# A change to a kernel

A Trainium2 kernel in Tile for eight cores. Each change is traced through the code before it is run; then its result is given, and at the end why.

## The inputs

From the reference program:

~~~python
D_MODEL = 1024
BATCH = 1
SEQ = 512
DEPTH = 2
N_MIXERS = 2
N_META = 16
N_HEADS = 8
HEAD_DIM = D_MODEL // (2 * N_HEADS)
V_DIM = 2 * HEAD_DIM
CONV_WIDTH = 3
CONV_GROUPS = 8
D_FF = 4 * D_MODEL
Q_BLOCK = 128
RMS_EPS = 1e-6
N_ATTN_LAYERS = (DEPTH + 1) // 2
N_CONV_LAYERS = DEPTH // 2
DEPTH_2 = 1
CHUNK = 64
D_MIX = D_MODEL
D_POOL = D_MIX // 2
POOL_WINDOWS = (2, 4, 8, 16)
N_POOL_GROUPS = len(POOL_WINDOWS)
POOL_GROUP = D_POOL // N_POOL_GROUPS
D_RWKV = D_MIX - D_POOL
RWKV_HEAD = 64
N_RWKV_HEADS = D_RWKV // RWKV_HEAD
DECAY_LORA = 64
AAA_LORA = 64
D_SHIFT = 3 * D_RWKV + DECAY_LORA + AAA_LORA
D_IN = 2 * D_POOL + D_SHIFT + D_RWKV
NORM_EPS = 1e-6
GN_EPS = 64e-5
_drawn_inputs = setup_float32
def setup_float32(seed=0):
    out = dict(first_inputs(seed))
    for name, value in second_inputs(seed + 1).items():
        if name != "x":
            out[name + "_2"] = value
    return out
def setup_float32(seed=0):
    import zlib
    import numpy as np
    out = dict(_drawn_inputs(seed))
    spreads = {}
    factors = {'pool_scale_2': 7.931,
     'a0_2': 6.386,
     'k_k_2': 21.71,
     'k_a_2': 3.415,
     'gn_gain_2': 6.109,
     'gn_bias_2': 28.195}
    for name, (base, spread) in spreads.items():
        noise = np.random.default_rng([zlib.crc32(name.encode()), seed]).standard_normal(out[name].shape)
        drawn = base * np.exp(spread * noise) if base else spread * noise
        out[name] = __import__('jax').numpy.asarray(drawn.astype(out[name].dtype))
    for name, factor in factors.items():
        out[name] = (out[name] * factor).astype(out[name].dtype)
    return out
def setup_inputs():
    return {k: jnp.asarray(v).astype(jnp.bfloat16) for k, v in setup_float32(0).items()}
~~~

## The kernel

This version passes the check below. Parts that the changes do not touch are left out, as marked.

~~~python
import math
import concourse.bass as bass
from concourse import mybir
from concourse.masks import make_identity
BF = mybir.dt.bfloat16
F32 = mybir.dt.float32
U8 = mybir.dt.uint8
AF = mybir.ActivationFunctionType
OP = mybir.AluOpType
AXL = mybir.AxisListType
GROUPS = [list(range(8))]
EPS = 1e-6
GN_EPS = 64e-5
CDEC = math.exp(-0.5)
_ALL = ("core_a", "core_b", "hbm")
def input_shard_spec():
    return {
        "w_up": (None, None, _ALL),
        "w_down": (None, _ALL, None),
    }
def kernel(tc, ins, outs):
    nc = tc.nc
    V, S, G, T, SY = nc.vector, nc.scalar, nc.gpsimd, nc.tensor, nc.sync
    pid = nc.partition_id()
    def after(bi, dep):
        tc.add_manual_dep(bi.ins, dep.ins.name, mybir.DependencyInfo(mybir.DependencyClass.Sync, mybir.DependencyReason.DATA), reason="load gate")
    def bc(ap, shape, axis):
        return ap.unsqueeze(axis).to_broadcast(shape)
    S.preload_act_table_set("natural_log_exp_and_others")
    def nosync(bi, dep):
        tc.add_manual_dep(bi.ins, dep.ins.name, mybir.DependencyInfo(mybir.DependencyClass.NoSync, mybir.DependencyReason.DATA), reason="order")
    def rsq(out, in_, eps, scale=1.0, tmp=None, bias2=None):
        tmp = out if tmp is None else tmp
        n = out.shape[0]
        a = S.activation(out=tmp, in_=in_, func=AF.Ln, bias=eps[0:n], scale=scale)
        if bias2 is None:
            b = S.activation(out=out, in_=tmp, func=AF.Exp, scale=-0.5)
        else:
            b = S.activation(out=out, in_=tmp, func=AF.Exp, scale=-0.5, bias=bias2[0:n])
        return a, b
    with tc.sbuf_pool(name="wts", bufs=1) as W, tc.sbuf_pool(name="per", bufs=1) as P, tc.sbuf_pool(name="rot", bufs=2) as R2:
        win_cm = tc.sbuf_pool(name="win", bufs=1)
        WI = win_cm.__enter__()
        w_in1 = WI.tile([128, 8, 3072], BF, name="w_in1")
        warm = P.tile([128, 128], BF, name="warm")
        V.memset(warm[:], 0.0)
        xt = P.tile([128, 4, 1024], BF, name="xt", tag="ev")
# ... lines 48 to 50 left out
        xm = P.tile([16, 1024], BF, name="xm")
        S.dma_start(out=xm[:], in_=ins["meta_tokens"][:, :])
        wq = P.tile([128, 8, 3, 128], BF, name="wq", tag="dcv")
        for j in range(3):
            SY.dma_start(out=wq[:, :, j, :], in_=ins["w_in"][0, :, bass.ds(pid * 128 + j * 1024, 128)].rearrange("(k p) c -> p k c", p=128))
        vrow = P.tile([128, 128], BF, name="vrow")
        G.memset(vrow[:], 0.0)
        vrow2 = P.tile([128, 128], BF, name="vrow2")
        G.memset(vrow2[:], 0.0)
        S.dma_start(out=vrow[0:64, :], in_=ins["norm_g"].rearrange("l j (k p) -> (l j k) p", p=128))
        S.dma_start(out=vrow[104:105, :], in_=ins["subln_g"][:, :])
        lv = P.tile([128, 256], BF, name="lv")
        S.dma_start(out=lv[:], in_=ins["lambda_params"][0].rearrange("a b -> (a b)").partition_broadcast(128))
        def late_vectors(mm):
# ... lines 65 to 71 left out
            for i, nm in enumerate(["w0_2", "a0_2", "k_k_2", "k_a_2", "r_k_2", "gn_gain_2", "gn_bias_2"]):
                if nm == "r_k_2":
                    src = ins[nm][0].rearrange("h n -> (h n)")[bass.ds(pid * 64, 64)]
                else:
                    src = ins[nm][0, bass.ds(pid * 64, 64)]
                after(SY.dma_start(out=vrow2[108 + i:109 + i, :].rearrange("o (a b) -> o a b", a=2), in_=src.unsqueeze(0).to_broadcast([2, 64]).unsqueeze(0)), mm)
            after(SY.dma_start(out=vrow2[115:116, 0:64], in_=ins["pool_scale_2"][0, bass.ds(pid * 64, 64)].unsqueeze(0)), mm)
        epsc = P.tile([128, 4], F32, name="epsc")
# ... lines 80 to 82 left out
        G.memset(epsc[:, 3:4], 0.0)
        eps1, epsg, ln10, zero1 = epsc[:, 0:1], epsc[:, 1:2], epsc[:, 2:3], epsc[:, 3:4]
        ident = P.tile([128, 128], BF, name="ident")
        make_identity(nc, ident[:])
        onesD = P.tile([128, 128], BF, name="onesD")
        G.memset(onesD[:], 1.0 / 1024)
        ones128 = P.tile([128, 128], BF, name="ones128")
        G.memset(ones128[:], 1.0 / 128)
        slt = P.tile([128, 8], F32, name="slt")
        for h in range(8):
            G.memset(slt[:, h:h + 1], 8.0 * 2.0 ** -(h + 1))
        slope = P.tile([128, 1], F32, name="slope")
        V.tensor_copy(slope[:], slt[:, bass.ds(pid, 1)])
        bt_i = P.tile([128, 528], F32, name="bt_i", tag="part0")
        G.iota(bt_i[:], pattern=[[1, 528]], base=-400, channel_multiplier=-1, allow_small_or_imprecise_dtypes=True)
        bt = P.tile([128, 528], F32, name="bt", tag="part1")
        V.tensor_scalar(out=bt[:], in0=bt_i[:], scalar1=slope[:], scalar2=None, op0=OP.mult)
        B8 = P.tile([128, 528], F32, name="B8", tag="part2")
        G.affine_select(out=B8[:], in_=bt[:], compare_op=OP.is_ge, fill=-1e30, base=400, pattern=[[-1, 528]], channel_multiplier=1)
        B8m = P.tile([2, 16], F32, name="B8m")
        bmi = P.tile([2, 16], F32, name="bmi")
        G.iota(bmi[:], pattern=[[1, 16]], base=-14, channel_multiplier=-1, allow_small_or_imprecise_dtypes=True)
        bmt = P.tile([2, 16], F32, name="bmt")
        V.tensor_scalar(out=bmt[:], in0=bmi[:], scalar1=slope[0:2], scalar2=None, op0=OP.mult)
        lastm = G.affine_select(out=B8m[:], in_=bmt[:], compare_op=OP.is_ge, fill=-1e30, base=14, pattern=[[-1, 16]], channel_multiplier=1)
        def load_sq(src, name, **kw):
            w = W.tile([128, 8, 1024], BF, name=name, tag="wo", bufs=2)
            return w
        hres = P.tile([128, 8, 66], F32, name="hres")
        halo = nc.dram_tensor("halo_rows", [8, 2, 1024], BF)
        nosync(G.dma_start(out=halo[0], in_=ins["meta_tokens"][14:16, :]), lastm)
        nosync(G.dma_start(out=halo[1:8], in_=ins["x"][0, 0:448, :].rearrange("(j t) d -> j t d", t=64)[:, 62:64, :]), lastm)
        xo = P.tile([66, 1024], BF, name="xo", tag="maT")
        nosync(G.dma_start(out=xo[2:66, :], in_=ins["x"][0, bass.ds(pid * 64, 64), :]), lastm)
        G.dma_start(out=xo[0:2, :], in_=halo[bass.ds(pid, 1)].rearrange("o t d -> (o t) d"))
        w_out0 = W.tile([128, 8, 1024], BF, name="w_out0", tag="wo", bufs=2)
        SY.dma_start(out=w_out0[:], in_=ins["w_out"][0].rearrange("(k p) c -> p k c", p=128))
        wup0 = W.tile([128, 8, 512], BF, name="wup0", tag="wup")
        SY.dma_start(out=wup0[:], in_=ins["w_up"][0].rearrange("(k p) c -> p k c", p=128))
        wdn0 = W.tile([128, 4, 1024], BF, name="wdn0", tag="wdn")
        SY.dma_start(out=wdn0[:], in_=ins["w_down"][0].rearrange("(k p) c -> p k c", p=128))
        for q in range(3):
            SY.dma_start(out=w_in1[:, q, :], in_=ins["w_in"][1, q * 128:(q + 1) * 128, :])
        hT = P.tile([128, 8, 528], BF, name="hT", tag="rec")
        QK = P.tile([128, 2, 528], BF, name="QK", tag="part3")
        Vt = [P.tile([128, 128], BF, name=f"Vt{t}") for t in range(4)]
        Vm = P.tile([16, 128], BF, name="Vm")
        ob = P.tile([128, 8, 66], BF, name="ob")
        oall = P.tile([128, 8, 66], BF, name="oall")
        vec = P.tile([128, 128], F32, name="vec")
        gs = P.tile([128, 1], F32, name="gs")
        psA_cm = tc.psum_pool(name="psA", bufs=1)
        PS = psA_cm.__enter__()
        def pst(shape=(128, 512), dt=F32, tag="A", bufs=4, name=None):
            return PS.tile(list(shape), dt, name=name or "pst", tag=tag, bufs=bufs)
        pwm = pst()
        def ballast(n):
            for _ in range(n):
                T.matmul(pwm[:, 0:128], warm[:], warm[:], start=True, stop=True)
        ballast(60)
        pv = pst(dt=BF, shape=(128, 128))
        T.transpose(pv[:], vrow[:], ident[:])
        V.tensor_copy(vec[:], pv[:])
        V.tensor_scalar(out=gs[:], in0=vec[:, 104:105], scalar1=0.8, scalar2=None, op0=OP.mult)
        ballast(22)
        ss = P.tile([128, 5], F32, name="ss")
        V.memset(ss[:], 1024.0)
        rs = P.tile([128, 5], F32, name="rs")
        dgs = {}
        for lo, hi, work in ((0, 2, ((0, 0), (1, 1))), (2, 5, ((2, 1), (4, 0), (3, 0)))):
            for t, on_v in work:
                x, n = (xm, 16) if t == 4 else (xts[t], 128)
                if on_v:
                    junkv = R2.tile([128, 1024], BF, name="junkv")
                    V.tensor_tensor_reduce(out=junkv[0:n], in0=x[0:n, :], in1=x[0:n, :], scale=1.0, scalar=0.0, op0=OP.mult, op1=OP.add, accum_out=ss[0:n, t:t + 1])
                else:
                    junk = R2.tile([128, 1024], BF, name="junk")
                    sq_ = S.activation(out=junk[0:n], in_=x[0:n, :], func=AF.Square, accum_out=ss[0:n, t:t + 1])
            if lo == 2:
                nosync(sq_, rs_exp)
            rs_exp = rsq(rs[:, lo:hi], ss[:, lo:hi], eps1, scale=1.0 / 1024)[1]
            for t in range(lo, hi):
                dg = P.tile([128, 128], BF, name=f"dg{t}")
                lastdg = V.tensor_scalar(out=dg[:], in0=ident[:], scalar1=rs[:, t:t + 1], scalar2=None, op0=OP.mult)
                dgs[t] = dg
        lvv = lv[:].rearrange("p (a b n) -> p a b n", a=2, b=2)
        lpr = P.tile([128, 2, 64], F32, name="lpr")
        l0 = V.tensor_tensor(out=lpr[:], in0=lvv[:, :, 0, :], in1=lvv[:, :, 1, :], op=OP.mult)
        nosync(l0, lastdg)
        lsum = P.tile([128, 2], F32, name="lsum")
        V.tensor_reduce(out=lsum[:], in_=lpr[:], axis=AXL.X, op=OP.add)
        lex = P.tile([128, 2], F32, name="lex")
        S.activation(out=lex[:], in_=lsum[:], func=AF.Exp)
        nlam = P.tile([128, 1], F32, name="nlam")
        V.tensor_scalar(out=nlam[:], in0=lex[:, 1:2], scalar1=lex[:, 0:1], scalar2=-0.2, op0=OP.subtract, op1=OP.add)
        def stageA(x, n, col0, t):
            dg = dgs[t]
            for q in range(2):
                pt = pst()
                for kk in range(4):
                    k = 4 * q + kk
                    T.matmul(pt[:, kk * n:(kk + 1) * n], x[0:n, k * 128:(k + 1) * 128], dg[0:n, 0:n], start=True, stop=True)
                if q == 0:
                    V.tensor_tensor(out=hT[:, 4 * q:4 * q + 4, col0:col0 + n], in0=pt[:, 0:4 * n].rearrange("p (k n) -> p k n", k=4),
                                    in1=bc(vec[:, 4 * q:4 * q + 4], [128, 4, n], 2), op=OP.mult)
                else:
                    for kk in range(4):
                        S.activation(out=hT[:, 4 + kk, col0:col0 + n], in_=pt[:, kk * n:(kk + 1) * n], func=AF.Copy, scale=vec[:, 4 + kk:5 + kk])
            if t in (0, 4):
                ballast(10)
            pq = pst()
            for j in range(2):
                for k in range(8):
                    T.matmul(pq[:, j * n:(j + 1) * n], wq[:, k, j, :], hT[:, k, col0:col0 + n], start=(k == 0), stop=(k == 7))
            for k in range(8):
                T.matmul(pq[0:n, 256:384], hT[:, k, col0:col0 + n], wq[:, k, 2, :], start=(k == 0), stop=(k == 7))
            S.copy(out=QK[:, :, col0:col0 + n], in_=pq[:, 0:2 * n].rearrange("p (j n) -> p j n", j=2))
            return pq
        def attend(i):
            if i < 0:
                nq, q0, nk, c0 = 2, 14, 0, 0
            else:
                nq, q0, nk, c0 = 128, 16 + 128 * i, 128 * (i + 1), 128 * (3 - i)
            sums = R2.tile([128, 2], F32, name="sums")
            nmx = R2.tile([128, 2], F32, name="nmx")
            ps = []
            for c in range(2):
                sp = PS.tile([128, 1024], F32, name="sp", tag="S", bufs=2)
                T.matmul(sp[0:nq, 496:512], QK[64 * c:64 * c + 64, 0, q0:q0 + nq], QK[64 * c:64 * c + 64, 1, 0:16], start=True, stop=True)
                if nk:
                    T.matmul(sp[0:nq, 512:512 + nk], QK[64 * c:64 * c + 64, 0, q0:q0 + nq], QK[64 * c:64 * c + 64, 1, 16:16 + nk], start=True, stop=True)
                tn = R2.tile([128, 528], F32, name="tn")
                bias = B8m[:, 0:16] if i < 0 else B8[:, c0:528]
                V.tensor_tensor_reduce(out=tn[0:nq, 0:16 + nk], in0=sp[0:nq, 496:512 + nk], in1=bias, scale=-0.125, scalar=3e38,
                                       op0=OP.add, op1=OP.min, accum_out=nmx[0:nq, c:c + 1])
                p = R2.tile([128, 528], BF, name=f"p{c}")
                S.activation(out=p[0:nq, 0:16 + nk], in_=tn[0:nq, 0:16 + nk], func=AF.Exp, bias=nmx[0:nq, c:c + 1], scale=-1.0, accum_out=sums[0:nq, c:c + 1])
                ps.append(p)
            rr = R2.tile([128, 2], F32, name="rr")
            V.reciprocal(rr[0:nq], sums[0:nq])
            d0 = R2.tile([128, 128], BF, name="d0")
            d1 = R2.tile([128, 128], BF, name="d1")
            V.tensor_scalar(out=d0[0:nq, 0:nq], in0=ident[0:nq, 0:nq], scalar1=rr[0:nq, 0:1], scalar2=None, op0=OP.mult)
            V.tensor_scalar(out=d1[0:nq, 0:nq], in0=ident[0:nq, 0:nq], scalar1=rr[0:nq, 1:2], scalar2=nlam[0:nq], op0=OP.mult, op1=OP.mult)
            po = pst()
            T.matmul(po[0:16, 256:256 + nq], ps[0][0:nq, 0:16], d0[0:nq, 0:nq], start=True, stop=False)
            T.matmul(po[0:16, 256:256 + nq], ps[1][0:nq, 0:16], d1[0:nq, 0:nq], start=False, stop=True)
            am = R2.tile([16, 128], BF, name="am")
            V.tensor_copy(am[:, 0:nq], po[0:16, 256:256 + nq])
            nb = nk // 128
            if nb:
                pa = pst()
                for b in range(nb):
                    T.matmul(pa[:, 128 * b:128 * b + 128], ps[0][:, 16 + 128 * b:144 + 128 * b], d0[:], start=True, stop=False)
                    T.matmul(pa[:, 128 * b:128 * b + 128], ps[1][:, 16 + 128 * b:144 + 128 * b], d1[:], start=False, stop=True)
                aT = R2.tile([128, 512], BF, name="aT")
                (S.copy if i != 3 else V.tensor_copy)(out=aT[:, 0:nk], in_=pa[:, 0:nk])
            T.matmul(po[:, 0:nq], Vm[:], am[:, 0:nq], start=True, stop=(nb == 0))
            for b in range(nb):
                T.matmul(po[:, 0:nq], Vt[b][:], aT[:, 128 * b:128 * b + 128], start=False, stop=(b == nb - 1))
            sq = R2.tile([128, 128], BF, name="sqo")
            S.activation(out=sq[:, 0:nq], in_=po[:, 0:nq], func=AF.Square)
            T.matmul(po[:, 128:128 + nq], ones128[:], sq[:, 0:nq], start=True, stop=True)
            rsd = R2.tile([128, 128], F32, name="rsd")
            rsq(rsd[:, 0:nq], po[:, 128:128 + nq], eps1)
            if i < 0:
                V.scalar_tensor_tensor(out=ob[:, 0, 0:2], in0=po[:, 0:nq], scalar=gs[:], in1=rsd[:, 0:nq], op0=OP.mult, op1=OP.mult)
            else:
                V.scalar_tensor_tensor(out=ob[:, 2 * i:2 * i + 2, 2:66], in0=po[:, 0:128].rearrange("p (a b) -> p a b", a=2), scalar=gs[:],
                                       in1=rsd[:, 0:128].rearrange("p (a b) -> p a b", a=2), op0=OP.mult, op1=OP.mult)
                na_ = 2 if i < 3 else 1
                lasto = V.scalar_tensor_tensor(out=ob[:, 2 * i + 1:2 * i + 1 + na_, 0:2], in0=po[:, 0:128].rearrange("p (a b) -> p a b", a=2)[:, 0:na_, 62:64], scalar=gs[:],
                                               in1=rsd[:, 0:128].rearrange("p (a b) -> p a b", a=2)[:, 0:na_, 62:64], op0=OP.mult, op1=OP.mult)
                return lasto
        def tile_qkv(t):
            pq = stageA(xts[t], 128, 16 + 128 * t, t)
            V.tensor_copy(Vt[t][:], pq[:, 256:384])
        tile_qkv(0)
        pq = stageA(xm, 16, 0, 4)
        V.tensor_copy(Vm[:], pq[0:16, 256:384])
        tile_qkv(1)
        attend(-1)
        attend(0)
        tile_qkv(2)
        attend(1)
        tile_qkv(3)
        attend(2)
        lasto = attend(3)
        for q in range(2):
            pr = pst()
            for kk in range(4):
                k = 4 * q + kk
                mm = T.matmul(pr[:, kk * 66:kk * 66 + 66], xo[:, k * 128:(k + 1) * 128], ident[0:66, 0:66], start=True, stop=True)
                if kk == 0:
                    after(mm, lasto)
            V.tensor_copy(hres[:, 4 * q:4 * q + 4, :], pr[:, 0:264].rearrange("p (k n) -> p k n", k=4))
        def exchange(dst, src, **kw):
            with tc.collective(replica_groups=GROUPS, shared_outs=[dst], sems=1) as cc:
                (recv,) = cc.sems
                inc = cc.remote_dma_broadcast_einops(dst, src, remote_sem=recv, **kw)
                cc.wait_inc(recv, inc, acquire=[dst])
        exchange(oall[:], ob[:], rearrange="R p S f -> S p R f")
        psA_cm.__exit__(None, None, None)
        PS_cm = tc.psum_pool(name="psB", bufs=1)
        PS = PS_cm.__enter__()
        def ps1(name="b", dt=F32, w=512):
            return PS.tile([128, w], dt, name=name, tag="B", bufs=8)
        M_ = P
        def stat_rstd(sq, n):
            st = ps1("st")
            for k in range(8):
                T.matmul(st[:, 0:n], onesD[:], sq[:, k, 0:n], start=(k == 0), stop=(k == 7))
            rstd = R2.tile([128, 66], F32, name="rstd")
            rsq(rstd[:, 0:n], st[:, 0:n], eps1)
            return rstd
        def post_norm(mps, gcol, n, o):
            sq = R2.tile([128, 8, 66], BF, name="sq")
            mg = R2.tile([128, 8, 66], F32, name="mg")
            for q in range(2):
                S.activation(out=sq[:, 4 * q:4 * q + 4, 0:n], in_=mps[q], func=AF.Square)
                V.tensor_tensor(out=mg[:, 4 * q:4 * q + 4, 0:n], in0=mps[q], in1=bc(vec[:, gcol + 4 * q:gcol + 4 * q + 4], [128, 4, n], 2), op=OP.mult)
            rstd = stat_rstd(sq, n)
            V.tensor_tensor(out=mg[:, :, 0:n], in0=mg[:, :, 0:n], in1=bc(rstd[:, 0:n], [128, 8, n], 1), op=OP.mult)
            V.tensor_tensor(out=hres[:, :, o:o + n], in0=hres[:, :, o:o + n], in1=mg[:, :, 0:n], op=OP.add)
        def pre_norm(gcol, n, o, out):
            sq = R2.tile([128, 8, 66], BF, name="sq")
            hg = R2.tile([128, 8, 66], F32, name="hg")
            S.activation(out=sq[:, :, 0:n], in_=hres[:, :, o:o + n], func=AF.Square)
            V.tensor_tensor(out=hg[:, :, 0:n], in0=hres[:, :, o:o + n], in1=bc(vec[:, gcol:gcol + 8], [128, 8, n], 2), op=OP.mult)
            rstd = stat_rstd(sq, n)
            V.tensor_tensor(out=out, in0=hg[:, :, 0:n], in1=bc(rstd[:, 0:n], [128, 8, n], 1), op=OP.mult)
        def proj(w, rhs, n, hook=None):
            mps = []
            for q in range(2):
                pm = ps1("pm")
                for kk in range(4):
                    c = 4 * q + kk
                    for k in range(8):
                        mm = T.matmul(pm[:, kk * n:(kk + 1) * n], w[:, k, c * 128:(c + 1) * 128], rhs(k), start=(k == 0), stop=(k == 7))
                        if hook is not None and c == 0 and k == 0:
                            hook(mm)
                mps.append(pm[:, 0:4 * n].rearrange("p (k n) -> p k n", k=4))
            return mps
        def mlp(wup, wdn, gpre, gpost, n, o, l, hooks, hook2):
            hb = R2.tile([128, 8, n], BF, name=f"hb{l}", bufs=1)
            pre_norm(gpre, n, o, hb[:])
            ev = P.tile([128, 8, 8, n], BF, name=f"ev{l}", tag="ev")
            exchange(ev[:], hb[:], repeat="R p a f -> S p R a f")
            aT = P.tile([128, 4, 2, 4 * n], BF, name=f"aT{l}", tag="maT")
            for j in range(4):
                for hf in range(2):
# ... lines 334 to 338 left out
                    ru = R2.tile([128, 4 * n], BF, name="ru")
                    S.activation(out=ru[:], in_=pu[:, 0:4 * n], func=AF.Relu)
                    V.tensor_tensor(out=aT[:, j, hf, :], in0=ru[:], in1=ru[:], op=OP.mult)
            rec = P.tile([128, 4, 8, 2, n], BF, name=f"rec{l}", tag="rec")
            parts = [P.tile([128, 8, 2, n], BF, name=f"part{l}{g}", tag=f"part{g}") for g in range(4)]
            with tc.collective(replica_groups=GROUPS, shared_outs=[rec[:]], sems=4) as cc:
                for g in range(4):
                    for c in range(2):
                        for hf in range(2):
# ... lines 348 to 353 left out
                            if hf == 0:
                                V.tensor_copy(dst, src)
                            else:
                                S.copy(out=dst, in_=src)
                    inc = cc.remote_dma_broadcast_einops(rec[:, g], parts[g][:], remote_sem=cc.sems[g], rearrange="R p S c f -> S p R c f")
                    cc.wait_inc(cc.sems[g], inc, acquire=[rec[:, g]])
            mps = []
            for q in range(2):
# ... lines 362 to 370 left out
        w_out1 = W.tile([128, 8, 1024], BF, name="w_out1", tag="wo", bufs=2)
        def load_win(lo, hi, mm):
            for q in range(lo, hi):
                after(SY.dma_start(out=w_in1[:, q, :], in_=ins["w_in"][1, q * 128:(q + 1) * 128, :]), mm)
        wz = W.tile([128, 8, 576], BF, name="wz")
        lw = P.tile([128, 64], BF, name="lw")
        pw = P.tile([128, 64], BF, name="pw")
        later = {}
        def load_wz(lo, hi, mm):
            wi = ins["w_in_2"][0].rearrange("(k p) c -> p k c", p=128)
            for (c0, wd, off) in ((256, 128, 2560), (0, 64, pid * 64 + 1024), (64, 64, pid * 64 + 1536),
                                  (128, 64, pid * 64 + 2048), (192, 64, pid * 64 + 2688),
                                  (384, 128, (pid // 2) * 128), (512, 64, pid * 64 + 512))[lo:hi]:
                src = wi[:, :, off:off + wd] if isinstance(off, int) else wi[:, :, bass.ds(off, wd)]
                after(SY.dma_start(out=wz[:, :, c0:c0 + wd], in_=src), mm)
        def hook_a(mm):
            later["mm"] = mm
            load_win(6, 8, mm)
            late_vectors(mm)
        def hook_b(mm):
            after(SY.dma_start(out=w_out1[:], in_=ins["w_out"][1].rearrange("(k p) c -> p k c", p=128)), mm)
            later["wup"] = W.tile([128, 8, 512], BF, name="wup1", tag="wup")
            later["wdn"] = W.tile([128, 4, 1024], BF, name="wdn1", tag="wdn")
            after(SY.dma_start(out=later["wup"][:], in_=ins["w_up"][1].rearrange("(k p) c -> p k c", p=128)), mm)
            after(SY.dma_start(out=later["wdn"][:], in_=ins["w_down"][1].rearrange("(k p) c -> p k c", p=128)), mm)
        mps = proj(w_out0, lambda k: oall[:, k, :], 66, hook=lambda mm: load_win(3, 6, mm))
        post_norm(mps, 8, 66, 0)
        mlp(wup0, wdn0, 16, 24, 66, 0, 0, hook_a, hook_b)
        pv2 = ps1("pv2", dt=BF, w=1024)
        T.transpose(pv2[:, 0:128], vrow2[:], ident[:])
        V.tensor_copy(vec[:, 64:104], pv2[:, 64:104])
        V.tensor_copy(vec[:, 105:128], pv2[:, 105:128])
        def gate(bi):
            after(bi, later["mm"])
        def cmask(name, dt=BF):
            t = P.tile([128, 128], dt, name=name)
            return t
        bones = P.tile([128, 128], BF, name="bones")
# ... lines 409 to 411 left out
        b64 = P.tile([128, 128], BF, name="b64")
        gate(G.tensor_scalar(out=b64[:], in0=bones[:], scalar1=1.0 / 64, scalar2=None, op0=OP.mult))
        cent = P.tile([128, 128], BF, name="cent")
        G.tensor_tensor(out=cent[:], in0=ident[:], in1=b64[:], op=OP.subtract)
        rkm = P.tile([128, 128], BF, name="rkm")
        gate(G.tensor_scalar(out=rkm[:], in0=bones[:], scalar1=vec[:, 112:113], scalar2=None, op0=OP.mult))
        I32 = mybir.dt.int32
        pi = R2.tile([128, 64], I32, name="pi")
        gate(G.iota(pi[:], pattern=[[0, 64]], base=0, channel_multiplier=1))
        V.tensor_scalar(out=pi[:], in0=pi[:], scalar1=63, scalar2=None, op0=OP.bitwise_and)
        fi = R2.tile([128, 64], I32, name="fi")
        gate(G.iota(fi[:], pattern=[[1, 64]], base=0, channel_multiplier=0))
        xi = R2.tile([128, 64], I32, name="xi")
        V.tensor_tensor(out=xi[:], in0=pi[:], in1=fi[:], op=OP.bitwise_xor)
        mk = P.tile([128, 5, 64], BF, name="mk")
        for j, op in enumerate((OP.is_gt, OP.is_lt, OP.is_le, OP.is_lt, OP.is_le)):
            V.tensor_tensor(out=mk[:, j, :], in0=pi[:], in1=fi[:], op=op)
        i64 = P.tile([128, 64], BF, name="i64")
        V.tensor_tensor(out=i64[:], in0=pi[:], in1=fi[:], op=OP.is_equal)
        lmask = []
        for lb in range(6):
            ybm = R2.tile([128, 64], I32, name="ybm")
            V.tensor_scalar(out=ybm[:], in0=xi[:], scalar1=lb, scalar2=None, op0=OP.logical_shift_right)
            lm = P.tile([128, 4, 2, 64], U8, name=f"lm{lb}")
# ... lines 436 to 439 left out
        smask = P.tile([128, 256], F32, name="smask")
        gate(G.memset(smask[:], 1.0))
        gate(G.memset(smask[:].rearrange("p (c t) -> p c t", t=64)[:, :, 0:1], 0.0))
        ptab = P.tile([128, 8, 5], F32, name="ptab")
        for c in range(8):
            w = 2 << (c // 2)
            for l in range(4):
                gate(G.memset(ptab[:, c, l:l + 1], 1.0 if w > (1 << l) else 0.0))
            gate(G.memset(ptab[:, c, 4:5], float(w)))
        pcol = P.tile([128, 5], F32, name="pcol")
        V.tensor_copy(pcol[:], ptab[:, bass.ds(pid, 1), :].rearrange("p o c -> p (o c)"))
        cnt = P.tile([128, 16], F32, name="cnt")
        gate(G.iota(cnt[:], pattern=[[1, 16]], base=1, channel_multiplier=0, allow_small_or_imprecise_dtypes=True))
        rcnt = P.tile([128, 17], F32, name="rcnt")
        V.tensor_scalar(out=rcnt[:, 0:16], in0=cnt[:], scalar1=pcol[:, 4:5], scalar2=None, op0=OP.min)
        V.tensor_copy(rcnt[:, 16:17], pcol[:, 4:5])
        V.reciprocal(rcnt[:], rcnt[:])
        v2 = P.tile([128, 8], F32, name="v2")
        V.tensor_scalar(out=v2[:, 0:3], in0=vec[:, 105:108], scalar1=-1.0, scalar2=1.0, op0=OP.mult, op1=OP.add)
        V.tensor_scalar(out=v2[:, 3:5], in0=vec[:, 108:110], scalar1=0.5, scalar2=None, op0=OP.mult)
        V.tensor_scalar(out=v2[:, 5:6], in0=vec[:, 111:112], scalar1=0.5, scalar2=None, op0=OP.mult)
        V.tensor_scalar(out=v2[:, 6:7], in0=vec[:, 111:112], scalar1=-0.5, scalar2=1.0, op0=OP.mult, op1=OP.add)
        hc = P.tile([128, 8, 66], BF, name="hc")
        pre_norm(32, 66, 0, hc[:])
        wup1, wdn1 = later["wup"], later["wdn"]
        w2 = W.tile([128, 8, 1024], BF, name="w2", tag="wo", bufs=2)
        def load_w2(hh, mm):
            after(SY.dma_start(out=w2[64 * hh:64 * hh + 64], in_=ins["w_out_2"][0, 512 * hh:512 * hh + 512, :].rearrange("(r p) c -> p r c", p=64)), mm)
        def hook_d(mm):
            load_wz(0, 7, mm)
            after(SY.dma_start(out=lw[0:64, :], in_=ins["w_up_2"][0, :, bass.ds(pid * 64, 64)]), mm)
            after(SY.dma_start(out=lw[64:128, :], in_=ins["a_up_2"][0, :, bass.ds(pid * 64, 64)]), mm)
            after(SY.dma_start(out=pw[:], in_=ins["pool_w_2"][0, bass.ds(pid // 2, 1), :, bass.ds((pid % 2) * 64, 64)].rearrange("o c d -> (o c) d")), mm)
        dcv = P.tile([128, 24, 128], BF, name="dcv")
        for jk in range(24):
            G.tensor_scalar(out=dcv[:, jk, :], in0=ident[:], scalar1=vec[:, 80 + jk:81 + jk], scalar2=None, op0=OP.mult)
        by = P.tile([128, 8, 64], BF, name="by")
        for q in range(2):
# ... lines 478 to 485 left out
            cs = R2.tile([128, 4, 66], BF, name="cs")
            S.copy(out=cs[:], in_=pcs[0])
            cu = R2.tile([128, 4, 66], BF, name="cu")
            V.tensor_tensor(out=cu[:], in0=pcs[1], in1=cs[:], op=OP.mult)
            bs = R2.tile([128, 4, 64], BF, name="bs")
# ... lines 491 to 501 left out
        X = P.tile([128, 4, 2, 64], BF, name="X")
        G.tensor_copy(X[:].rearrange("p a b t -> p (a b) t"), i64[:].unsqueeze(1).to_broadcast([128, 8, 64]))
        late_cm = tc.sbuf_pool(name="late", bufs=1, reuse_waits="tile")
        LT = late_cm.__enter__()
        h5 = LT.tile([128, 8, 64], BF, name="h5")
        pre_norm(64, 64, 2, h5[:])
        ev = P.tile([128, 8, 8, 64], BF, name="ev2", tag="ev")
        exchange(ev[:], h5[:], repeat="R p a f -> S p R a f")
        def zmm(c0, m):
            pz = ps1("pz")
            for k in range(8):
                later["zmm"] = T.matmul(pz[0:m, :], wz[:, k, c0:c0 + m], ev[:, :, k, :], start=(k == 0), stop=(k == 7))
            return pz
        def shifted(pz, idx):
            zs = R2.tile([128, 513], BF, name="zs")
            G.memset(zs[:, 0:1], 0.0)
            S.activation(out=zs[:, 1:513], in_=pz[:], func=AF.Copy, scale=vec[:, 105 + idx:106 + idx])
            return zs
        def chunked(ap, hh):
            return ap.rearrange("p (s two t) -> p s two t", two=2, t=64)[:, :, hh, :]
        def shift_split(pz, zs, idx, dsts):
            for (dst, row) in dsts:
                for hh in range(2):
                    V.scalar_tensor_tensor(out=dst[64 * hh:64 * hh + 64].rearrange("p (s t) -> p s t", t=64), in0=chunked(pz[row:row + 64, :], hh), scalar=v2[row:row + 64, idx:idx + 1],
                                           in1=chunked(zs[row:row + 64, 0:512], hh), op0=OP.mult, op1=OP.add)
        def lt(shape, dt, name):
            return LT.tile(shape, dt, name=name)
# ... lines 529 to 534 left out
        sh3 = lt([128, 512], BF, "sh3")
        V.scalar_tensor_tensor(out=sh3[:], in0=pz3[:], scalar=v2[:, 2:3], in1=zs[:, 0:512], op0=OP.mult, op1=OP.add)
        tanhs.append(S.activation(out=sh3[0:64, :], in_=sh3[0:64, :], func=AF.Tanh))
        pz1 = zmm(0, 128)
# ... lines 539 to 544 left out
        thw = lt([128, 256], F32, "thw")
        tanhs.append(S.activation(out=thw[:], in_=plw[:, 0:256], func=AF.Tanh, scale=0.5, bias=v2[:, 3:4]))
        tha = lt([128, 256], F32, "tha")
        tanhs.append(S.activation(out=tha[:], in_=pla[:, 0:256], func=AF.Tanh, scale=0.5, bias=v2[:, 4:5]))
        zs = shifted(pz1, 0)
        shift_split(pz1, zs, 0, ((ks_, 64), (rs_, 0)))
        logw = lt([128, 256], F32, "logw")
        V.tensor_scalar(out=logw[:], in0=thw[:], scalar1=-CDEC / 2, scalar2=-CDEC / 2, op0=OP.mult, op1=OP.add)
        L = lt([128, 256], F32, "Lc")
        V.tensor_tensor_scan(out=L[:], data0=smask[:], data1=logw[:], initial=0.0, op0=OP.mult, op1=OP.add)
        L3 = L[:].rearrange("p (c t) -> p c t", t=64)
        D1 = lt([128, 256], F32, "D1")
        D13 = D1[:].rearrange("p (c t) -> p c t", t=64)
        V.tensor_tensor(out=D13, in0=L3, in1=L3[:, :, 31:32].to_broadcast([128, 4, 64]), op=OP.subtract)
        D3 = lt([128, 256], F32, "D3")
        V.tensor_tensor(out=D3[:], in0=D1[:], in1=logw[:], op=OP.subtract)
        E1, E2, E3 = [lt([128, 256], F32, n) for n in ("E1", "E2", "E3")]
        S.activation(out=E3[:], in_=D3[:], func=AF.Exp)
        S.activation(out=E2[:], in_=D1[:], func=AF.Exp, scale=-1.0)
        S.activation(out=E1[:], in_=D1[:], func=AF.Exp)
        kk0 = lt([128, 256], F32, "kk0")
        G.tensor_scalar(out=kk0[:], in0=ks_[:], scalar1=vec[:, 110:111], scalar2=None, op0=OP.mult)
        ksq = lt([128, 256], BF, "ksq")
        S.activation(out=ksq[:], in_=ks_[:], func=AF.Square, scale=vec[:, 110:111])
        pks = ps1("pks")
        T.matmul(pks[:, 0:256], bones[:], ksq[:], start=True, stop=True)
        rn = lt([128, 256], F32, "rn")
        V.tensor_scalar(out=rn[:], in0=pks[:, 0:256], scalar1=1e-24, scalar2=None, op0=OP.max)
        kt = lt([128, 256], F32, "kt")
        V.tensor_scalar(out=kt[:], in0=tha[:], scalar1=v2[:, 5:6], scalar2=v2[:, 6:7], op0=OP.mult, op1=OP.add)
        k2 = lt([128, 256], F32, "k2")
        V.tensor_tensor(out=k2[:], in0=kt[:], in1=ks_[:], op=OP.mult)
        kap = lt([128, 256], BF, "kap")
        V.tensor_tensor(out=kap[:], in0=k2[:], in1=E2[:], op=OP.mult)
        na = lt([128, 256], F32, "na")
        G.tensor_scalar(out=na[:], in0=tha[:], scalar1=-0.5, scalar2=-0.5, op0=OP.mult, op1=OP.add)
        nae = lt([128, 256], F32, "nae")
        G.tensor_tensor(out=nae[:], in0=na[:], in1=E2[:], op=OP.mult)
        AR = lt([128, 2, 256], BF, "AR")
        V.tensor_tensor(out=AR[:, 1, :], in0=rs_[:], in1=E1[:], op=OP.mult)
# ... lines 585 to 587 left out
        tgb = lt([128, 256], F32, "tgb")
        tanhs.append(S.activation(out=tgb[:], in_=gb_[:], func=AF.Tanh, scale=0.5))
        pz5 = zmm(512, 64)
        tga = P.tile([64, 512], F32, name="tga", tag="maT")
        tanhs.append(S.activation(out=tga[:], in_=pz5[0:64, :], func=AF.Tanh, scale=0.5))
        pre = S.preload_act_table_set("natural_log_exp_and_others")
        for tt in tanhs:
            nosync(pre, tt)
        la, _ = rsq(rn[:], rn[:], zero1, scale=2.0 ** 20, bias2=ln10)
        nosync(la, pre)
        kk = lt([128, 256], F32, "kk")
        V.tensor_tensor(out=kk[:], in0=kk0[:], in1=rn[:], op=OP.mult)
        V.tensor_tensor(out=AR[:, 0, :], in0=kk[:], in1=E3[:], op=OP.mult)
        bn = lt([128, 256], BF, "bn")
        V.tensor_tensor(out=bn[:], in0=kk[:], in1=nae[:], op=OP.mult)
        pz4 = zmm(384, 128)
        u0 = P.tile([128, 528], F32, name="u0", tag="part0")
        G.memset(u0[:, 0:16], 0.0)
        S.copy(out=u0[:, 16:528], in_=pz4[:])
        def ch(c):
            return slice(64 * (c % 2), 64 * (c % 2) + 64), c // 2, slice(64 * (c // 2), 64 * (c // 2) + 64)
        CM = lt([128, 4, 5, 64], BF, "CM")
        TOK = lt([128, 4, 5, 64], BF, "TOK")
        WU = lt([128, 4, 2, 64], BF, "WU")
        ptk = ps1("ptk", dt=BF, w=1024)
        ptv = ptk[:].rearrange("p (s j t) -> p s j t", s=4, j=4)
        for c in range(8):
# ... lines 615 to 617 left out
        S.copy(out=TOK[:, :, 3:5, :], in_=ptv[:, :, 2:4, :])
        pas = []
        for sl in range(4):
            pa = ps1("pa")
            pas.append(pa)
            for hh in range(2):
                rows, _, cols = ch(2 * sl + hh)
                arv = AR[rows, :, cols]
                T.matmul(pa[rows, 0:64], AR[rows, 0, cols], bn[rows, cols], start=True, stop=True)
                T.matmul(pa[rows, 64:192].rearrange("p (a t) -> p a t", a=2), bn[rows, cols], arv, start=True, stop=True)
                T.matmul(pa[rows, 192:320].rearrange("p (a t) -> p a t", a=2), kap[rows, cols], arv, start=True, stop=True)
            V.tensor_tensor(out=CM[:, sl], in0=pa[:, 0:320].rearrange("p (a t) -> p a t", a=5), in1=mk[:], op=OP.mult)
        for g in range(2):
            V.copy_predicated(X[:, 2 * g:2 * g + 2], lmask[0][:, 2 * g:2 * g + 2], CM[:, 2 * g:2 * g + 2, 0:2, :])
        ptk2 = ps1("ptk2", dt=BF, w=1024)
        ptv2 = ptk2[:, 0:512].rearrange("p (s j t) -> p s j t", s=4, j=2)
        def side_work():
            for c in range(8):
                rows, sl, cols = ch(c)
                T.transpose(ptv2[rows, sl, 0, :], AR[rows, 0, cols], ident[rows, rows])
                T.transpose(ptv2[rows, sl, 1, :], bn[rows, cols], ident[rows, rows])
            S.copy(out=TOK[:, :, 0, :], in_=ptv2[:, :, 0, :])
            S.copy(out=TOK[:, :, 2, :], in_=ptv2[:, :, 1, :])
            pm = ps1("pmv")
            for c in range(8):
                rows, sl, cols = ch(c)
                T.matmul(pm[rows, cols], CM[rows, sl, 3, :], TOK[rows, sl, 4, :], start=True, stop=True)
            S.copy(out=TOK[:, :, 1, :], in_=pm[:, 0:256].rearrange("p (s t) -> p s t", t=64))
        for li in range(1, 6):
            last = li == 5
            lo = 1 if last else 0
            m12s, rrs, mss = [], [], []
            for g in range(2):
# ... lines 651 to 657 left out
                ms = R2.tile([128, 2, 2, 64], BF, name=f"ms{g}")
# ... lines 659 to 674 left out
        G.tensor_copy(lcx[0:64, 1:4], D13[64:128, 0:3, 63])
        G.tensor_tensor(out=lcx[:], in0=lcx[:], in1=L3[:, :, 31], op=OP.add)
        esc = lt([128, 4], F32, "esc")
        S.activation(out=esc[:], in_=lcx[:], func=AF.Exp)
        RQ = lt([128, 4, 64], BF, "RQ")
        GT = lt([128, 4, 64], BF, "GT")
        HS = lt([128, 4, 64], F32, "HS")
        Z = lt([128, 4, 64], BF, "Z")
# ... lines 683 to 685 left out
        for g in range(2):
            for c in range(4 * g, 4 * g + 4):
                rows, sl, _ = ch(c)
                T.matmul(pwv[rows, sl, :], X[rows, sl, 1, :], TOK[rows, sl, 0:2, :].rearrange("p a t -> p (a t)"), start=True, stop=True)
            (S.copy if g == 0 else V.tensor_copy)(out=WU[:, 2 * g:2 * g + 2].rearrange("p s a t -> p s (a t)"), in_=pwv[:, 2 * g:2 * g + 2, :])
        pg = ps1("pg")
        ph = ps1("ph")
# ... lines 693 to 702 left out
        V.tensor_tensor(out=HS[64:128], in0=phv[64:128], in1=esc[64:128].unsqueeze(2).to_broadcast([64, 4, 64]), op=OP.mult)
        V.tensor_copy(Z[64:128, 0, :], HS[64:128, 0, :])
        V.tensor_tensor(out=GT[:], in0=pg[:, 0:256].rearrange("p (s t) -> p s t", t=64), in1=i64[:].unsqueeze(1).to_broadcast([128, 4, 64]), op=OP.add)
        V.tensor_tensor(out=HS[0:64, 1:4], in0=phv[0:64, 1:4], in1=esc[0:64, 1:4].unsqueeze(2).to_broadcast([64, 3, 64]), op=OP.mult)
        pzcs = []
        yzp = ps1("yzp")
        def outputs():
            for c in range(8):
                rows, sl, cols = ch(c)
                T.matmul(prq[rows, cols], WU[rows, sl, 0, :], CM[rows, sl, 2, :], start=True, stop=True)
            for c in range(8):
                rows, sl, cols = ch(c)
                T.matmul(yps[rows, cols], TOK[rows, sl, 4, :], CM[rows, sl, 4, :], start=True, stop=False)
                T.matmul(yps[rows, cols], WU[rows, sl, 1, :], CM[rows, sl, 2, :], start=False, stop=True)
            V.tensor_tensor(out=RQ[:].rearrange("p s t -> p (s t)"), in0=prq[:, 0:256], in1=AR[:, 1, :], op=OP.add)
        for c in range(1, 7):
            rows, sl, cols = ch(c)
            orow, osl, _ = ch(c + 1)
            pz_ = ps1("pzc")
            T.matmul(pz_[orow, 0:64], GT[rows, sl, :], Z[rows, sl, :], start=True, stop=True)
            V.scalar_tensor_tensor(out=Z[orow, osl, :], in0=pz_[orow, 0:64], scalar=esc[orow, osl:osl + 1], in1=HS[orow, osl, :], op0=OP.mult, op1=OP.add)
            if c == 1:
                outputs()
# ... lines 726 to 729 left out
        for l in range(4):
            nx = P.tile([128, 528], F32, name=f"us{l}", tag=f"part{1 + l % 2}")
            G.memset(nx[:, 0:16], 0.0)
            G.tensor_scalar(out=nx[:, 16:528], in0=prev[:, 16 - (1 << l):528 - (1 << l)], scalar1=pcol[:, l:l + 1], scalar2=None, op0=OP.mult)
            G.tensor_tensor(out=nx[:, 16:528], in0=nx[:, 16:528], in1=prev[:, 16:528], op=OP.add)
            prev = nx
        pl = P.tile([128, 512], F32, name="pl", tag="part3")
# ... lines 737 to 739 left out
        G.tensor_tensor(out=plb[:], in0=pl[:], in1=u0[:, 16:528], op=OP.subtract)
        V.tensor_scalar(out=tga[:], in0=tga[:], scalar1=0.5, scalar2=0.5, op0=OP.mult, op1=OP.add)
        V.tensor_tensor(out=tga[:], in0=tga[:], in1=pz5[0:64, :], op=OP.mult)
        pmix = ps1("pmix")
        T.matmul(pmix[0:64, :], pw[:], plb[:], start=True, stop=True)
        ysrc = lt([128, 8, 64], BF, "ysrc")
        V.scalar_tensor_tensor(out=ysrc[0:64].rearrange("p a b -> p (a b)"), in0=pmix[0:64, :], scalar=vec[0:64, 115:116], in1=tga[:], op0=OP.mult, op1=OP.mult)
# ... lines 747 to 749 left out
        T.matmul(pbo[:, 0:256], rkm[:], rk[:], start=True, stop=True)
        V.tensor_scalar(out=tgb[:], in0=tgb[:], scalar1=0.5, scalar2=0.5, op0=OP.mult, op1=OP.add)
        sg = lt([128, 256], F32, "sg")
        V.tensor_tensor(out=sg[:], in0=tgb[:], in1=gb_[:], op=OP.mult)
        p1 = lt([128, 256], F32, "p1")
        V.tensor_tensor(out=p1[:], in0=pbo[:, 0:256], in1=vs_[:], op=OP.mult)
        V.scalar_tensor_tensor(out=p1[:], in0=p1[:], scalar=vec[:, 114:115], in1=sg[:], op0=OP.add, op1=OP.mult)
        sgg = lt([128, 256], F32, "sgg")
        V.tensor_scalar(out=sgg[:], in0=sg[:], scalar1=vec[:, 113:114], scalar2=None, op0=OP.mult)
        yi = lt([128, 256], F32, "yi")
        S.copy(out=yi[:], in_=yps[:, 0:256])
        yb = lt([128, 256], BF, "yb")
        V.tensor_tensor(out=yb[:], in0=yzp[:, 0:256], in1=yi[:], op=OP.add)
        pyc = ps1("pyc")
        T.matmul(pyc[:, 0:256], cent[:], yb[:], start=True, stop=True)
        ysq = lt([128, 256], BF, "ysq")
        S.activation(out=ysq[:], in_=pyc[:, 0:256], func=AF.Square)
        yg = lt([128, 256], F32, "yg")
        V.tensor_tensor(out=yg[:], in0=pyc[:, 0:256], in1=sgg[:], op=OP.mult)
# ... lines 769 to 772 left out
        V.tensor_tensor(out=yg[:], in0=yg[:], in1=rv[:], op=OP.mult)
        for hh in range(2):
            V.tensor_tensor(out=ysrc[64:128].rearrange("p (s two) t -> p s two t", two=2)[:, :, hh, :], in0=yg[64 * hh:64 * hh + 64].rearrange("p (s t) -> p s t", t=64),
                            in1=p1[64 * hh:64 * hh + 64].rearrange("p (s t) -> p s t", t=64), op=OP.add)
        yall = LT.tile([128, 8, 64], BF, name="yall")
        exchange(yall[:], ysrc[:], rearrange="R p S f -> S p R f")
        mps = proj(w2, lambda k: yall[:, k, :], 64)
        for q in range(2):
            V.tensor_tensor(out=hres[:, 4 * q:4 * q + 4, 2:66], in0=mps[q], in1=hres[:, 4 * q:4 * q + 4, 2:66], op=OP.add)
        xf = LT.tile([128, 8, 64], BF, name="xf")
        pre_norm(72, 64, 2, xf[:])
        pf = ps1("pf", dt=BF, w=1024)
        for n in range(8):
            T.transpose(pf[64 * (n // 4):64 * (n // 4) + 64, 128 * (n % 4):128 * (n % 4) + 128], xf[:, n, :], ident[:])
        fo = LT.tile([128, 512], BF, name="fo")
        V.tensor_copy(fo[:, 0:256], pf[:, 0:256])
        S.copy(out=fo[:, 256:512], in_=pf[:, 256:512])
        allo = P.tile([128, 8, 512], BF, name="allo", tag="ev")
        exchange(allo[:], fo[:], repeat="R p f -> S p R f")
        for hh in range(2):
            eng = SY if hh == 0 else S
            eng.dma_start(out=outs[0][0].rearrange("(r t) d -> t r d", t=64)[:, :, 512 * hh:512 * hh + 512], in_=allo[64 * hh:64 * hh + 64])
        late_cm.__exit__(None, None, None)
        PS_cm.__exit__(None, None, None)
~~~

## The check

Each version is built for the chip and then run in the instruction-level simulator with its race detector on. The run must end, and the outputs must be finite and agree with the reference within bounds. A version can fail by a data race, a semaphore race, a deadlock, NaN or inf, wrong values, a read of memory that it has not written, or a refusal by the build. The simulator fills memory that was never written with NaN and refuses most reads of bytes that still belong to an earlier tile. Tile gives a tile its slot at its first write; tiles of one tag take their slots in the order in which the code first writes them, while other ready work may be reordered; a deadlock over slots is found when the kernel is built.

## Change 1, to the kernel above

~~~diff
--- before.py
+++ after.py
@@ -133,7 +133,7 @@
         gs = P.tile([128, 1], F32, name="gs")
         psA_cm = tc.psum_pool(name="psA", bufs=1)
         PS = psA_cm.__enter__()
-        def pst(shape=(128, 512), dt=F32, tag="A", bufs=4, name=None):
+        def pst(shape=(128, 512), dt=F32, tag="A", bufs=3, name=None):
             return PS.tile(list(shape), dt, name=name or "pst", tag=tag, bufs=bufs)
         pwm = pst()
         def ballast(n):
@@ -188,7 +188,7 @@
                 else:
                     for kk in range(4):
                         S.activation(out=hT[:, 4 + kk, col0:col0 + n], in_=pt[:, kk * n:(kk + 1) * n], func=AF.Copy, scale=vec[:, 4 + kk:5 + kk])
-            if t in (0, 4):
+            if t == 0:
                 ballast(10)
             pq = pst()
             for j in range(2):
@@ -207,14 +207,26 @@
             nmx = R2.tile([128, 2], F32, name="nmx")
             ps = []
             for c in range(2):
-                sp = PS.tile([128, 1024], F32, name="sp", tag="S", bufs=2)
-                T.matmul(sp[0:nq, 496:512], QK[64 * c:64 * c + 64, 0, q0:q0 + nq], QK[64 * c:64 * c + 64, 1, 0:16], start=True, stop=True)
-                if nk:
-                    T.matmul(sp[0:nq, 512:512 + nk], QK[64 * c:64 * c + 64, 0, q0:q0 + nq], QK[64 * c:64 * c + 64, 1, 16:16 + nk], start=True, stop=True)
+                sp = pst(tag="S", bufs=2, name="sp")
+                qc, kc = QK[64 * c:64 * c + 64, 0, q0:q0 + nq], QK[64 * c:64 * c + 64, 1]
                 tn = R2.tile([128, 528], F32, name="tn")
-                bias = B8m[:, 0:16] if i < 0 else B8[:, c0:528]
-                V.tensor_tensor_reduce(out=tn[0:nq, 0:16 + nk], in0=sp[0:nq, 496:512 + nk], in1=bias, scale=-0.125, scalar=3e38,
-                                       op0=OP.add, op1=OP.min, accum_out=nmx[0:nq, c:c + 1])
+                acc = nmx[0:nq, c:c + 1]
+                if i == 3:
+                    if c == 0:
+                        spm = pst(tag="T", name="spm")
+                        nmm = R2.tile([128, 2], F32, name="nmm")
+                        for cc in range(2):
+                            T.matmul(spm[:, 16 * cc:16 * cc + 16], QK[64 * cc:64 * cc + 64, 0, q0:q0 + nq], QK[64 * cc:64 * cc + 64, 1, 0:16], start=True, stop=True)
+                    T.matmul(sp[:], qc, kc[:, 16:528], start=True, stop=True)
+                    V.tensor_tensor_reduce(out=tn[:, 0:16], in0=spm[:, 16 * c:16 * c + 16], in1=B8[:, 0:16], scale=-0.125, scalar=3e38,
+                                           op0=OP.add, op1=OP.min, accum_out=nmm[:, c:c + 1])
+                    V.tensor_tensor_reduce(out=tn[:, 16:528], in0=sp[:], in1=B8[:, 16:528], scale=-0.125, scalar=nmm[:, c:c + 1],
+                                           op0=OP.add, op1=OP.min, accum_out=acc)
+                else:
+                    T.matmul(sp[0:nq, 0:16 + nk], qc, kc[:, 0:16 + nk], start=True, stop=True)
+                    bias = B8m[:, 0:16] if i < 0 else B8[:, c0:528]
+                    V.tensor_tensor_reduce(out=tn[0:nq, 0:16 + nk], in0=sp[0:nq, 0:16 + nk], in1=bias, scale=-0.125, scalar=3e38,
+                                           op0=OP.add, op1=OP.min, accum_out=acc)
                 p = R2.tile([128, 528], BF, name=f"p{c}")
                 S.activation(out=p[0:nq, 0:16 + nk], in_=tn[0:nq, 0:16 + nk], func=AF.Exp, bias=nmx[0:nq, c:c + 1], scale=-1.0, accum_out=sums[0:nq, c:c + 1])
                 ps.append(p)
@@ -224,14 +236,14 @@
             d1 = R2.tile([128, 128], BF, name="d1")
             V.tensor_scalar(out=d0[0:nq, 0:nq], in0=ident[0:nq, 0:nq], scalar1=rr[0:nq, 0:1], scalar2=None, op0=OP.mult)
             V.tensor_scalar(out=d1[0:nq, 0:nq], in0=ident[0:nq, 0:nq], scalar1=rr[0:nq, 1:2], scalar2=nlam[0:nq], op0=OP.mult, op1=OP.mult)
-            po = pst()
+            po = pst(tag="T", name="po")
             T.matmul(po[0:16, 256:256 + nq], ps[0][0:nq, 0:16], d0[0:nq, 0:nq], start=True, stop=False)
             T.matmul(po[0:16, 256:256 + nq], ps[1][0:nq, 0:16], d1[0:nq, 0:nq], start=False, stop=True)
             am = R2.tile([16, 128], BF, name="am")
             V.tensor_copy(am[:, 0:nq], po[0:16, 256:256 + nq])
             nb = nk // 128
             if nb:
-                pa = pst()
+                pa = pst(tag="T", name="pa")
                 for b in range(nb):
                     T.matmul(pa[:, 128 * b:128 * b + 128], ps[0][:, 16 + 128 * b:144 + 128 * b], d0[:], start=True, stop=False)
                     T.matmul(pa[:, 128 * b:128 * b + 128], ps[1][:, 16 + 128 * b:144 + 128 * b], d1[:], start=False, stop=True)
@@ -260,14 +272,10 @@
         tile_qkv(0)
         pq = stageA(xm, 16, 0, 4)
         V.tensor_copy(Vm[:], pq[0:16, 256:384])
-        tile_qkv(1)
-        attend(-1)
-        attend(0)
-        tile_qkv(2)
-        attend(1)
-        tile_qkv(3)
-        attend(2)
-        lasto = attend(3)
+        for t in (1, 2, 3):
+            tile_qkv(t)
+        for i in range(-1, 4):
+            lasto = attend(i)
         for q in range(2):
             pr = pst()
             for kk in range(4):
~~~

### Trace

1. The hunks in order.
 - `pst` default `bufs` goes from 4 to 3: tag "A" in pool `psA`.
 - `if t in (0, 4)` becomes `if t == 0`: ten fewer ballast matmuls on `pwm`.
 - `sp` shrinks from [128, 1024] to [128, 512] F32, tag "S", 2 slots. For `i != 3` one matmul covers columns 0 to 16+nk. For `i == 3` the 16 meta columns of both heads go to a new tile `spm` (tag "T"), the other 512 go to `sp`, and the reduction is split through a new `nmm`.
 - `po` and `pa` move from tag "A" to tag "T" (3 slots).
 - The calls are reordered: `tile_qkv` for 1, 2, 3, then `attend` for -1 to 3.

2. PSUM space. Every `pst` tile is at most 512 F32 = 2 KiB, one bank. Tags: A 3, S 2, T 3, together 8 banks. The Trainium skill's PSUM page gives 8 banks per partition. The former use was A 4 plus S 2x2, also 8, so the pool fits exactly.

3. Does tag A at three slots deadlock? First writes run `pwm`, `pv`, then for t=0 `pt`, `pt`, `pq`. `pwm` is held until the t=0 ballast. `pv` is freed by `V.tensor_copy(vec[:], pv[:])`, so with `pwm` in one slot, `pt`(q=0) takes the third and `pt`(q=1) takes `pv`'s. The ten ballast matmuls depend on nothing later and then free `pwm`. `pq` takes that slot or the first `pt`'s, freed by the hT multiply. Later, each `pq` is freed by `S.copy` into QK and the V copy into `Vt` or `Vm`, neither of which waits on a later A tile. The meta tile (t=4) and t=1, 2, 3 repeat this with three free slots, and the two `pr` tiles at the end follow. The removed t=4 ballast is what would have kept `pwm` alive across further tiles. No cycle.

4. Does tag T deadlock? Sequence: po(-1); po, pa for i=0, 1, 2; then spm, po, pa for i=3. The largest set within one call is three. `po`(2) is freed by the last `scalar_tensor_tensor` of attend(2), which needs only `po`(2), `pa`(2) and earlier data. `spm` needs only QK, and its readers are the two short reductions. Closed by three slots and no backward need.

5. Tag S: two slots, c=0 and c=1 alternate. `sp` is read only by its reduction into `tn`. The next call's c=0 waits for that reader. Closed.

6. Shapes. i=-1: `sp[0:2, 0:16]`. i=0: 144 columns. i=2: 16+384 = 400. All fit 512. For i=3, `kc[:, 16:528]` is 512 columns, one bank exactly. `kc` is `QK[64c:64c+64, 1]`, 64 partitions by 528, at the same partitions as `qc`. The columns 0:16 then 16:16+nk were already adjacent in QK, and `c0 = 128*(3-i)` gives B8 a width of 528-c0 = 16+nk. Values agree for i < 3.

7. Values for i=3. `tn[:, 0:16]` takes `spm[:, 16c:16c+16]` with `B8[:, 0:16]`; `tn[:, 16:528]` takes `sp` with `B8[:, 16:528]`. The old call had c0=0 over the same 528. The second reduction starts at `nmm[:, c:c+1]` with op1 min, so `acc` becomes the minimum over all 528, provided the seed enters unscaled. It does: 3e38 scaled by -0.125 would have dominated a min in the passing code. `nmm` column c is written by the first reduction before it is read, and Tile tracks that dependency. Only one tensor input is in PSUM each time; the seed is an F32 [128,1] in SBUF. Whether the builder takes a pointer there stays a small unknown; the Trainium skill's account of scalar operands allows a [P,1] operand per partition in general.

8. What do the two matmuls into `spm` share? The loop `for cc in range(2)` unrolls to:
 - cc=0: `qc`-like operands at `QK[0:64, ...]`, output `spm[:, 0:16]`.
 - cc=1: operands at `QK[64:128, ...]`, output `spm[:, 16:32]`.
 Contraction rows are 0-63 and 64-127, hence two disjoint row tiles of the array. Outputs are all 128 partitions, hence all four quadrants, of one bank. Is anything ordering the writes? They are adjacent on TensorE, neither reads the other's result, columns are disjoint, and the slot wait sits before the first. Tile gives two TensorE instructions queue order only, and row tiles are the case where that is not enough.

9. Does queue order suffice on the chip? The Trainium skill's PSUM page states that different row tiles may not access the same bank at the same time and that software must synchronise them; two such writes into one bank x quadrant raise `PSUM_COLLISION`, with an error seen at four or more fp32 columns per matmul. Here there are 16. The skill's TensorE page says matmuls on distinct row groups run concurrently, with starts about 4 ns apart, so the two overlap. That is a bank conflict.

10. Does the earlier code have the same shape, which would make the suspicion empty? There each c had its own `sp`, so heads 0 and 1 wrote different banks; both matmuls inside one `sp` used the same rows. In the late stage, `pa[rows, 0:64]` with `AR[rows, ...]` puts row tile 0-63 into partitions 0-63 and row tile 64-127 into partitions 64-127: different quadrants. In `po`, K=16 with `Vm` and K=128 with `Vt[b]` both include row 0 onward, so they cannot sit side by side. The printed code of the passing version therefore keeps disjoint row tiles out of one bank x quadrant; `spm` is the first place that does not.

11. `has_written` in `spm`: cc=1 with `start=True` clears bits, not data, and nothing accumulates in that tile. Values would stand but for the collision.

12. Reordered calls. `attend(i)` reads QK, `Vt[b]` and `Vm`, all now written earlier. `lasto` is overwritten each trip; the last trip, i=3, goes through the `else` branch and returns the second `scalar_tensor_tensor`, so `after(mm, lasto)` gets an instruction. attend(-1) returns None, harmlessly replaced.

13. Forecast. Slots, shapes, values and the order of calls hold. The fault met first is in attend(3): the two neighbouring `spm` matmuls from row tiles 0 and 64 write one bank with nothing but queue order between them. It is present on any schedule that leaves them adjacent. The remaining doubts are whether the detector treats the pair as conflicting and the pointer seed of step 7. A PSUM bank conflict is expected.

Verdict before the run: it fails with a data race (chance of passing: 30 in 100).

### Result

The version failed with a data race.

~~~text
concourse.bass_interp.WorkerRaceCondition: Worker process crashed during simulation: 1 (exit code 1), 2 (exit code 1), 3 (exit code 1), 4 (exit code 1), 5 (exit code 1), 6 (exit code 1), 7 (exit code 1), 8 (exit code 1)
Worker 1 raised bass_rust.PsumBankConflict: PSUM bank conflict (core 0): PE WRITE(spm_714) and the earlier PE WRITE(spm_714) both use PSUM bank 7, partitions 0-31, and nothing orders them: the earlier instruction is PE instruction #594 and engine PE is only synchronized with PE instructions through #584. PSUM collision: two Tensor Engine matmuls from different row tiles (stationary operands at SBUF partitions 0 and 64, tiling mode 64x128) write the same PSUM bank quadrant (partitions 0-127 and 0-127) without ordering. The PE array runs different row tiles of one tiling mode concurrently; on tr [cut]
Prior Instruction I-716 :  PE Matmult out=[dt.float32@spm_714_set:[[512, 128], [1, 16]]] in=[dt.bfloat16@QK_193_set+528:[[1056, 64], [1, 16]], dt.bfloat16@QK_193_set+400:[[1056, 64], [1, 128]]] start_tensor_calc=True stop_tensor_calc=True tile_size=(64, 128) tile_position=(0, 0) ldweights=False  layer=timed_kernel
Current Instruction I-717 :  PE Matmult out=[dt.float32@spm_714_set+16:[[512, 128], [1, 16]]] in=[dt.bfloat16@QK_193_set+68112:[[1056, 64], [1, 16]], dt.bfloat16@QK_193_set+67984:[[1056, 64], [1, 128]]] start_tensor_calc=True stop_tensor_calc=True tile_size=(64, 128) tile_position=(64, 0) ldweights=False  update:S[PE_88]+=2 layer=timed_kernel
Prior Instruction Traceback:
File "kernel.py", line 278, in kernel
lasto = attend(i)
File "kernel.py", line 219, in attend
T.matmul(spm[:, 16 * cc:16 * cc + 16], QK[64 * cc:64 * cc + 64, 0, q0:q0 + nq], QK[64 * cc:64 * cc + 64, 1, 0:16], start=True, stop=True)
~~~

## Trying a fix

Steps 8 and 9 found it: the two `spm` matmuls, `tile_position=(0, 0)` and `(64, 0)`, write bank 7 across partitions 0-127 with only queue order between them. Each head can have its own `spm` bank, or a reused slot's reader wait; tag "T" can supply either.

~~~diff
--- before.py
+++ after.py
@@ -214,10 +214,9 @@
                 if i == 3:
                     if c == 0:
-                        spm = pst(tag="T", name="spm")
                         nmm = R2.tile([128, 2], F32, name="nmm")
-                        for cc in range(2):
-                            T.matmul(spm[:, 16 * cc:16 * cc + 16], QK[64 * cc:64 * cc + 64, 0, q0:q0 + nq], QK[64 * cc:64 * cc + 64, 1, 0:16], start=True, stop=True)
+                    spm = pst(tag="T", name="spm")
+                    T.matmul(spm[:, 0:16], qc, kc[:, 0:16], start=True, stop=True)
                     T.matmul(sp[:], qc, kc[:, 16:528], start=True, stop=True)
-                    V.tensor_tensor_reduce(out=tn[:, 0:16], in0=spm[:, 16 * c:16 * c + 16], in1=B8[:, 0:16], scale=-0.125, scalar=3e38,
+                    V.tensor_tensor_reduce(out=tn[:, 0:16], in0=spm[:, 0:16], in1=B8[:, 0:16], scale=-0.125, scalar=3e38,
                                            op0=OP.add, op1=OP.min, accum_out=nmm[:, c:c + 1])
                     V.tensor_tensor_reduce(out=tn[:, 16:528], in0=sp[:], in1=B8[:, 16:528], scale=-0.125, scalar=nmm[:, c:c + 1],
~~~

Each `spm` is written by one row tile; the second takes another bank or waits for the first's reduction. PSUM stays at 3 + 2 + 3 banks. Tag "T" now runs spm, spm, po, pa in attend(3), and each `spm` is freed by a reduction that needs no later tile, so no slot cycle. The build already accepted the pointer seed `nmm`; its value in the simulator remains the main risk, a small one. Chance of passing: 88 in 100.

The patched version passed the check.

The run confirms that with one `spm` per head the conflict is gone and that the pointer seed `nmm` gives right values; the patched version was not run on a chip. The patch cures the fault and keeps the split reduction and the new call order. It gives up the shared `spm` bank: attend(3) now passes four tag "T" tiles through three slots. No other printed place needs mending.

## Why change 1 failed

What decides is the rule on the Trainium skill's PSUM page: different row tiles may not write one bank and quadrant at once, disjoint columns included, and software must order them. Before the change each head had its own `sp`, so the two heads wrote different banks.

A run on a chip would be expected to fail too: the page measures error 1004 for such writes at four or more fp32 columns, and here each has 16. This kernel on a chip: not run.

The trace in hindsight. The forecast was right. Step 8 found the pair and step 9 decided it; both hold. Two doubts of step 13 are settled: the detector does treat the pair as a conflict, and a pointer as `scalar` builds and gives right values in the patched version, as `scalar=nmm[:, c:c + 1]`. The seed scaled by -0.125 would be about -3.75e37, as step 7 needs. Step 10 spoke only of printed code; left-out matmuls, likely those into `pg` and `ph` among them, stayed outside it, and the passing run raised no conflict there.

To carry over. When a change packs the results of several matmuls into one PSUM tile, check which row tiles their operands lie on: K=64 matmuls of one tiling mode at SBUF partitions 0 and 64, for example, are different row tiles, and queue order alone does not let them write the same bank and quadrant, even at disjoint columns.
